# A change to a kernel

A Trainium2 kernel in raw Bass. Each change is traced through the code before it is run; then its result is given, and at the end why.

## The inputs

From the reference program:

~~~python
D_MODEL = 1024
BATCH = 1
SEQ = 1024
DEPTH = 1
DEC_BATCH = 1
DEC_SEQ = 32
PAST_LEN = 1024
CHUNK = 64
N_META = 16
HEAD_DIM = 64
FOX_HEADS = 8
SB_HEADS = 8
FOX_WIDTH = FOX_HEADS * HEAD_DIM
SB_WIDTH = SB_HEADS * HEAD_DIM
Q_BLOCK = 128
NORM_EPS = 1e-6
MASK_VALUE = -1e30
PEER_HEADS = 8
PEER_N_KEYS = 128
PEER_N_EXPERTS = PEER_N_KEYS * PEER_N_KEYS
PEER_DK = 256
PEER_HALF = PEER_DK // 2
PEER_TOPK = 16
PEER_BLOCK = 256
IN_SIZES = (FOX_WIDTH, FOX_WIDTH, FOX_WIDTH, FOX_HEADS, SB_WIDTH, SB_WIDTH, SB_WIDTH, D_MODEL, D_MODEL)
IN_WIDTH = sum(IN_SIZES)
SPLIT_POINTS = tuple(int(s) for s in np.cumsum(IN_SIZES)[:-1])
kernel_name = "gated_fox_stickbreak_peer_stream_step"
_drawn_inputs = setup_inputs
def setup_inputs(seed: int = 0) -> dict:
    key = jax.random.key(seed)
    ks = jax.random.split(key, 24)
    nrm = lambda k, shape, s=1.0: jax.random.normal(k, shape, jnp.float32) * s
    cache_len = N_META + PAST_LEN
    return {
        "x_prompt": nrm(ks[0], (BATCH, SEQ, D_MODEL)),
        "x_sample": nrm(ks[1], (DEC_BATCH, DEC_SEQ, D_MODEL)),
        "cache_fox_k": nrm(ks[2], (DEPTH, DEC_BATCH, cache_len, FOX_HEADS, HEAD_DIM)),
        "cache_fox_v": nrm(ks[3], (DEPTH, DEC_BATCH, cache_len, FOX_HEADS, HEAD_DIM)),
        "cache_fox_logf": jax.nn.log_sigmoid(2.0 + nrm(ks[4], (DEPTH, DEC_BATCH, cache_len, FOX_HEADS), 0.5)),
        "cache_sb_k": nrm(ks[5], (DEPTH, DEC_BATCH, cache_len, SB_HEADS, HEAD_DIM)),
        "cache_sb_v": nrm(ks[6], (DEPTH, DEC_BATCH, cache_len, SB_HEADS, HEAD_DIM)),
        "meta_tokens": nrm(ks[7], (N_META, D_MODEL)),
        "norm_mix": 1.0 + nrm(ks[8], (DEPTH, D_MODEL), 0.02),
        "w_in": nrm(ks[9], (DEPTH, D_MODEL, IN_WIDTH), D_MODEL ** -0.5),
        "b_forget": 2.0 + nrm(ks[10], (DEPTH, FOX_HEADS), 0.1),
        "fox_q_norm": 1.0 + nrm(ks[11], (DEPTH, HEAD_DIM), 0.02),
        "fox_k_norm": 1.0 + nrm(ks[12], (DEPTH, HEAD_DIM), 0.02),
        "w_o_fox": nrm(ks[13], (DEPTH, FOX_WIDTH, D_MODEL), FOX_WIDTH ** -0.5),
        "w_o_sb": nrm(ks[14], (DEPTH, SB_WIDTH, D_MODEL), SB_WIDTH ** -0.5),
        "w_out": nrm(ks[15], (DEPTH, D_MODEL, D_MODEL), D_MODEL ** -0.5),
        "norm_ffn": 1.0 + nrm(ks[16], (DEPTH, D_MODEL), 0.02),
        "w_peer_q": nrm(ks[17], (DEPTH, D_MODEL, PEER_HEADS * PEER_DK), D_MODEL ** -0.5),
        "peer_sub_keys_1": nrm(ks[18], (DEPTH, PEER_N_KEYS, PEER_HALF), PEER_HALF ** -0.5),
        "peer_sub_keys_2": nrm(ks[19], (DEPTH, PEER_N_KEYS, PEER_HALF), PEER_HALF ** -0.5),
        "expert_u": nrm(ks[20], (DEPTH, PEER_N_EXPERTS, D_MODEL), D_MODEL ** -0.5),
        "expert_v": nrm(ks[21], (DEPTH, PEER_N_EXPERTS, D_MODEL), PEER_HEADS ** -0.5),
    }
def setup_inputs(seed=0):
    import zlib
    import numpy as np
    out = dict(_drawn_inputs(seed))
    spreads = {}
    factors = {'cache_fox_logf': 74.27,
     'norm_mix': 2.693,
     'fox_q_norm': 5.33,
     'fox_k_norm': 3.129,
     'norm_ffn': 4.852}
    for name, (base, spread) in spreads.items():
        noise = np.random.default_rng([zlib.crc32(name.encode()), seed]).standard_normal(out[name].shape)
        drawn = base * np.exp(spread * noise) if base else spread * noise
        out[name] = __import__('jax').numpy.asarray(drawn.astype(out[name].dtype))
    for name, factor in factors.items():
        out[name] = (out[name] * factor).astype(out[name].dtype)
    return out
~~~

## The kernel

This version passes the check below. Parts that the changes do not touch are left out, as marked.

~~~python
from contextlib import ExitStack
import concourse.bass as bass
from concourse import mybir
F32 = mybir.dt.float32
F32R = mybir.dt.float32r
BF16 = mybir.dt.bfloat16
U32 = mybir.dt.uint32
ALU = mybir.AluOpType
ACT = mybir.ActivationFunctionType
AX = mybir.AxisListType
P = 128
D = 1024
KD = D // P
HEADS = 8
DH = 64
WID = HEADS * DH
META = 16
NP = META + 1024
NS = 32
PAST = META + 1024
KS = PAST + NS
T = NP + NS
TILES = -(-T // P)
LAST = T - (TILES - 1) * P
EPS = 1e-6
MASK = -1e30
KINDS = 2
BANK = 512
START = 1
NK = 128
TOPK = 16
PAIRS = HEADS // 2
PW = 2 * DH
LOT = 4
NU = 9
ND = 4
LOTS = NK // LOT
WAVES = (((0,),), ((1, 2),), ((3, 4),), ((5, 6),), ((7,), (8,)))
CHUNKS = 16
NW = 3
CW = 4 * BANK
def rows_of(t):
    return P if t < TILES - 1 else LAST
def query_rows(t):
    return P if t < TILES - 1 else NS
def row_parts(t):
    if t < TILES - 1:
        return [(0, 0, P, META + t * P)]
    return [(1, 0, NS, 0), (0, NS, META, 0)]
def positions(t):
    if t < TILES - 1:
        return [(0, P, META + t * P)]
    return [(0, NS, NP), (NS, META, 0)]
def store_rows(eng, dests, src, t, sem):
    parts = row_parts(t)
    for which, r0, n, at in parts:
        eng.dma_start(dests[which][at:at + n, :], src[r0:r0 + n, :]).then_inc(sem, 16)
    return 16 * len(parts)
class Chain:
    def __init__(self, eng, sem, base=0):
        self.eng, self.sem, self.base, self.n = eng, sem, base, 0
    def __call__(self, ins):
        self.n += 1
        ins.then_inc(self.sem, 1)
        self.eng.wait_ge(self.sem, self.base + self.n)
def project(nc, io, dram, keep, consts):
    cq = keep["cq"]
    ident = consts["ident"]
    CH = 10
    NST, NPS = 4, 4
    with ExitStack() as ctx:
        sb = lambda n, s, d=F32: ctx.enter_context(nc.sbuf_tensor(n, s, d))
        sem = lambda n: ctx.enter_context(nc.semaphore(n))
# ... lines 74 to 94 left out
        ps = [ctx.enter_context(nc.psum_tensor(f"ps{i}", [P, BANK], F32)) for i in range(NPS)]
        pt = [ctx.enter_context(nc.psum_tensor(f"pt{i}", [P, BANK], F32)) for i in range(2)]
        pf = ctx.enter_context(nc.psum_tensor("pf", [P, BANK], F32))
        pc = ctx.enter_context(nc.psum_tensor("pc", [P, BANK], F32))
# ... lines 99 to 130 left out
        QK = (0, 1, 3, 4)
# ... lines 132 to 146 left out
        with nc.Block() as block:
# ... lines 148 to 169 left out
            def _(pe):
                def forget():
                    pe.wait_ge(small_in, 96)
                    for t in range(TILES):
                        for k in range(KD):
                            mm = nc.tensor.matmul(pf[0:rows_of(t), t * HEADS:(t + 1) * HEADS],
                                                  xg[:, k, t * P:t * P + rows_of(t)], wff[:, k, :],
                                                  start=k == 0, stop=k == KD - 1)
                    mm.then_inc(ff_ready, 1)
                def turn(c, t):
                    n, r = turn_no[c, t], rows_of(t)
                    if c in (0, 1):
                        pe.wait_ge(normed, norm_no[c, t] + 1)
                    else:
                        pe.wait_ge(staged, tiles.index((c, t)) + 1)
                    if n >= 2:
                        pe.wait_ge(turned_out, n - 1)
                    slot = tiles.index((c, t)) % NST
                    for g in range(4):
                        mm = nc.tensor.transpose(pt[n % 2][:, g * P:g * P + r],
                                                 stage[0:r, slot, g * P:(g + 1) * P], ident[0:r, 0:r])
                    mm.then_inc(turned, 1)
                pe.wait_ge(xg_ready, KD)
                forget()
                for n, (c, t) in enumerate(tiles):
# ... lines 195 to 201 left out
                    mm.then_inc(proj_ready, 1)
                    if n and tiles[n - 1] in turn_no:
                        turn(*tiles[n - 1])
                pe.wait_ge(logf_ready, 1)
# ... lines 206 to 219 left out
            def _(act):
# ... lines 221 to 228 left out
                def root(c, t):
                    act.wait_ge(hms, norm_no[c, t] + 1)
                    nc.scalar.activation(hs[0:rows_of(t), 1, :], hs[0:rows_of(t), 0, :], ACT.Sqrt).then_inc(hrt, 1)
                def turn_out(c, t):
                    n, r = turn_no[c, t], rows_of(t)
                    act.wait_ge(turned, n + 1)
                    if n >= 2:
                        act.wait_ge(t_stored[n % 2], turn_stored[n - 2])
                    src = pt[n % 2][:].rearrange("p (g t) -> p g t", g=4)[:, :, 0:r]
                    dst = tst[:, n % 2, :].rearrange("p (g t) -> p g t", g=4)[:, :, 0:r]
                    nc.scalar.activation(dst, src, ACT.Copy, scale=DH ** -0.5 if c in (0, 3) else 1.0).then_inc(turned_out, 1)
                act.wait_ge(rstd_ready, 1)
                for n, (c, t) in enumerate(tiles):
# ... lines 242 to 250 left out
                    nc.scalar.activation(dst, ps[n % NPS][0:r, :], ACT.Sigmoid if c >= 6 else ACT.Copy,
                                         scale=rstd[0:r, t:t + 1]).then_inc(staged, 1)
                    if n and tiles[n - 1] in norm_no:
                        root(*tiles[n - 1])
                    if n >= 2 and tiles[n - 2] in turn_no:
                        turn_out(*tiles[n - 2])
                act.wait_ge(ffz_ready, 1)
# ... lines 258 to 322 left out
            def _(pool):
                def store_turned(c, t):
                    n, r = turn_no[c, t], rows_of(t)
                    pool.wait_ge(turned_out, n + 1)
                    for r0, w, at in positions(t):
                        pool.dma_start(scratch[c][:, at:at + w].rearrange("(g p) t -> p g t", p=P),
                                       tst[:, n % 2, :].rearrange("p (g t) -> p g t", g=4)[:, :, r0:r0 + w]).then_inc(t_stored[n % 2], 16)
                vs = 0
                for n, (c, t) in enumerate(tiles):
# ... lines 332 to 343 left out
                    if c >= 6:
                        pool.dma_start(dram["gates"][t * P:t * P + r, (c - 6) * BANK:(c - 5) * BANK],
                                       stage[0:r, n % NST, :]).then_inc(s_stored[n % NST], 16)
                    if n >= 2 and tiles[n - 2] in turn_no:
                        store_turned(*tiles[n - 2])
                pool.wait_ge(logf_ready, 1)
# ... lines 350 to 361 left out
def keys_of(t):
    return META + (t + 1) * P if t < TILES - 1 else KS
def key_blocks(t):
    if t < TILES - 1:
        return [(j, META + j * P, P) for j in range(t + 1)] + [(8, 0, META)]
    return [(j, META + j * P, P) for j in range(8)] + [(8, 0, META), (9, PAST, NS)]
def turn_groups(t):
    blocks = key_blocks(t)
    return [blocks[i:i + 4] for i in range(0, len(blocks), 4)]
class Plan:
    def __init__(self):
        self.units, self.pairs, self.cks = [], [], []
# ... lines 374 to 405 left out
        self.pair_last = [last(1, i) for i in range(len(self.pairs))]
        self.ck_last = [max(n for n, u in enumerate(self.units) if u[2] == i and u[-1] == 0) for i in range(len(self.cks))]
        self.pair_loaded, total = [], [0, 0]
        for i, (g, sub, hp) in enumerate(self.pairs):
            total[i % 2] += 16 * (12 if sub[0] == TILES - 1 else 8)
            self.pair_loaded.append(total[i % 2])
        self.tiles = [sum(subs, ()) for subs in WAVES]
        self.lots = {}
        for g in range(1, len(WAVES)):
            steps = [("attend", g, s) for s in range(self.end[g] - self.first[g])]
            steps += [("merge", g, s) for s in range(len(merge_steps(self.tiles[g])))]
            first, count = self.tiles[g - 1][0] * LOTS, len(self.tiles[g - 1]) * LOTS
            for i, step in enumerate(steps):
                self.lots[step] = range(first + i * count // len(steps), first + (i + 1) * count // len(steps))
        self.rest = range(self.tiles[-1][0] * LOTS, ALL_SLOTS // LOT)
    def on_dve(self, k):
        j = k % NK
        return j % LOT == 0 or (j % LOT == 1 and j // LOT % 2 == 1)
def merge_steps(tiles):
    steps = [("outputs",), ("y", 0), ("y", 1), ("merged",), ("h", 0), ("h", 1), ("norm",), ("turned",)]
    picks = [(hp, ti) for hp in range(PAIRS) for ti in range(len(tiles))]
    for h in range(HEADS):
        ready = [x for x in picks[:1] if x[0] < h // 2]
        steps.append(("queries", h, ready[0] if ready else None))
        picks = picks[len(ready):]
    steps += [("halves", x) for x in picks]
    return steps + [("experts", ti, part) for ti in range(len(tiles)) for part in range(EXPERT_PARTS)]
EXPERT_PARTS = 5
ALL_SLOTS = (TILES - 1) * NK + NK // 4
def tile_of(k):
    return min(k // NK, TILES - 1)
def slots_to(t):
    return (t + 1) * NK if t < TILES - 1 else ALL_SLOTS
def stream(nc, io, dram, keep, consts):
    plan = Plan()
# ... lines 441 to 445 left out
    with ExitStack() as ctx:
        sb = lambda n, s, d=F32: ctx.enter_context(nc.sbuf_tensor(n, s, d))
        sem = lambda n: ctx.enter_context(nc.semaphore(n))
# ... lines 449 to 452 left out
        diag = [sb(f"diag{i}", [P, P]) for i in range(ND)]
        rows_u = sb("rows_u", [P, 4, NK], U32)
        gw = sb("gw", [P, 4, NK])
        dots = [sb(f"dots{i}", [P, LOT]) for i in range(2)]
        gel = [sb(f"gel{i}", [P, LOT]) for i in range(2)]
        wgt = [sb(f"wgt{i}", [P, LOT]) for i in range(2)]
        skt = sb("skt", [P, 2, NK])
        o = [[sb(f"o{k}{i}", [P, WID]) for i in range(2)] for k in range(KINDS)]
        rows_pk = sb("rows_pk", [P, NK // 4], U32)
        gw_pk = sb("gw_pk", [P, NK // 4])
        sel = sb("sel", [P, NS])
        stat = sb("stat", [P, 2, 4])
# ... lines 465 to 494 left out
        qh = [carve(2, 2 * P) for _ in range(2)]
        rest = [carve(4, NK) for _ in range(2)]
        top = [carve(2, HEADS, TOPK) for _ in range(2)]
        idx = [carve(2, HEADS, TOPK).bitcast(U32) for _ in range(2)]
# ... lines 499 to 501 left out
        picked_e = carve(2, HEADS, TOPK)
        rows_f = carve(NK)
        sm = carve(2, HEADS)
        n2t = ot
# ... lines 506 to 508 left out
        pv = ctx.enter_context(nc.psum_tensor("pv", [P, D], F32))
        pb = ctx.enter_context(nc.psum_tensor("pb", [P, 6, BANK], F32))
# ... lines 511 to 548 left out
        def normed_row(t):
            return nr[t % 3] if t < TILES - 1 else nr[TILES % 3]
        def slot_index(k):
            t, j = tile_of(k), k - tile_of(k) * NK
            return rows_u[:, t % 4, j:j + 1] if t < TILES - 1 else rows_pk[:, j:j + 1]
        def lot_gates(b):
            t, j = tile_of(b * LOT), b * LOT - tile_of(b * LOT) * NK
            return gw[:, t % 4, j:j + LOT] if t < TILES - 1 else gw_pk[:, j:j + LOT]
        def wave_heads(g):
            return g * HEADS
        def banks_before(g):
            return PAIRS * plan.tiles[g][0]
# ... lines 561 to 570 left out
        with nc.Block() as block:
# ... lines 572 to 597 left out
                def load_ck(i):
                    g, sub, h = plan.cks[i]
                    if i >= 3:
                        sp.wait_ge(minimum, plan.kind_no[plan.ck_last[i - 3]] + 1)
                    w, r = keys_of(sub[-1]), query_rows(sub[0])
                    src = dram["c_p"] if sub[0] < TILES - 1 else dram["c_s"]
                    sp.dma_start(ck[i % 3][0:r, 0:w], src[h:h + 1, 0:w].to_broadcast([r, w])).then_inc(ck_in[i % 3], 16)
                def load_chunk(g, c):
                    n = g * CHUNKS + c
                    if n >= NW:
                        wait_chunk_used(sp, *divmod(n - NW, CHUNKS))
                    sp.dma_start(wring[n % NW], io["w_stream"][c]).then_inc(chunk_in[n % NW], 16)
# ... lines 610 to 647 left out
            def _(pool):
# ... lines 649 to 658 left out
                def store_tile(t):
                    r = query_rows(t)
                    pool.wait_ge(ended, t + 1)
                    dst = io["y_p"][t * P:(t + 1) * P, :] if t < TILES - 1 else io["y_s"]
                    pool.dma_start(dst, hb[0:r]).then_inc(y_stored, 16)
                def load_tile(t):
                    r = query_rows(t)
                    pool.wait_ge(h_stored, 16 * (plan.tiles[[t in x for x in plan.tiles].index(True)][-1] + 1))
                    if t:
                        pool.wait_ge(y_stored, 16 * t)
                    pool.dma_start(hb[0:r], dram["h"][t * P:t * P + r, :]).then_inc(h_in, 16)
                for k in range(slots):
                    t, j = tile_of(k), k - tile_of(k) * NK
                    if j == 0:
                        if t < TILES - 1:
# ... lines 674 to 676 left out
                    gather(k)
                    if j == 5 * LOT and t:
                        store_tile(t - 1)
                    if j == (12 if t < TILES - 1 else 7) * LOT:
                        load_tile(t)
                store_tile(TILES - 1)
                pool.wait_ge(y_stored, 16 * TILES)
            @block.tensor
            def _(pe):
                def scores(n):
                    g, pair, cki, hp, hh, t, ti, tj, k = plan.units[n]
                    r, w = query_rows(t), keys_of(t)
                    diag_at = w - r
                    half = slice(hh * DH, (hh + 1) * DH)
                    pe.wait_ge(pair_in[pair % 2], plan.pair_loaded[pair])
                    for m, c0, c1 in plan.pieces[n]:
                        if m >= 3:
                            kind, count = plan.taken[m - 3]
                            pe.wait_ge(piece_taken[kind], count)
                        masked = c1 > diag_at
                        mm = nc.tensor.matmul(pb[0:r, m % 3, 0:c1 - c0], qt[k][pair % 2][half, tj * P:tj * P + r],
                                              kt[k][pair % 2][half, c0:c1], start=True, stop=not masked)
                        if masked:
                            m0 = max(diag_at, c0)
                            mm = nc.tensor.matmul(pb[0:r, m % 3, m0 - c0:c1 - c0], ident_b[:, 0:r],
                                                  masks[:, k, m0 - diag_at:c1 - diag_at], start=False, stop=True)
                        mm.then_inc(scored, 1)
                def turn(n, group):
                    g, pair, cki, hp, hh, t, ti, tj, k = plan.units[n]
                    r = query_rows(t)
                    i, blocks = plan.turns[n][group]
                    if group == 0:
                        pe.wait_ge(probs, n + 1)
                    if i >= 2:
                        pe.wait_ge(turned_out, i - 1)
                    for j, (slot, c0, w) in enumerate(blocks):
                        mm = nc.tensor.transpose(pb[0:w, 3 + i % 2, j * P:j * P + r], prob[k][plan.kind_no[n] % 2][0:r, c0:c0 + w],
                                                 ident[0:r, 0:r])
                    mm.then_inc(turned, 1)
                def values(n):
                    g, pair, cki, hp, hh, t, ti, tj, k = plan.units[n]
                    r = query_rows(t)
                    pe.wait_ge(turned_out, plan.turns[n][-1][0] + 1)
                    if n:
                        pe.wait_ge(o_out, n)
                    blocks = key_blocks(t)
                    for j, (slot, c0, w) in enumerate(blocks):
                        mm = nc.tensor.matmul(po[0:r], probt[n % 2][0:w, slot, 0:r],
                                              vt[k][pair % 2][0:w, slot, hh * DH:(hh + 1) * DH],
                                              start=j == 0, stop=j == len(blocks) - 1)
                    mm.then_inc(summed_up, 1)
                def background(b):
                    t = tile_of(b * LOT)
                    for k in range(b * LOT, (b + 1) * LOT):
                        if plan.on_dve(k):
                            continue
                        n = pe_slots[k]
                        first, last = pe_slots[t * NK], pe_slots[slots_to(t)] - 1
                        if n == first and t:
                            pe.wait_ge(ended, t)
                        pe.wait_ge(uv_in[k % NU], 16 * (k // NU + 1))
                        pe.wait_ge(diag_made, n + 1)
                        for c in range(2):
                            mm = nc.tensor.matmul(pv[:, c * BANK:(c + 1) * BANK], diag[n % ND][:],
                                                  uv[k % NU][:, 1, c * BANK:(c + 1) * BANK], start=n == first, stop=n == last)
                        mm.then_inc(valued, 1)
                def fold():
                    pe.wait_ge(sel_made, 1)
                    pe.wait_ge(closed, TILES)
                    for c in range(2):
                        mm = nc.tensor.matmul(pb[0:NS, c, :], sel[:], held[(TILES - 1) % 2][:, c * BANK:(c + 1) * BANK], start=True, stop=True)
                    mm.then_inc(folded, 1)
                def beside(step):
                    for b in plan.lots.get(step, ()):
                        if b:
                            background(b - 1)
                def attend(g):
                    n0, units = plan.first[g], plan.end[g] - plan.first[g]
                    for s in range(-2, units + 2):
                        turns = len(plan.turns[n0 + s - 1]) if 0 < s <= units else 0
                        for i in range(turns):
                            turn(n0 + s - 1, i)
                        if s + 2 < units:
                            scores(n0 + s + 2)
                        if 2 <= s:
                            values(n0 + s - 2)
                        if 0 <= s < units:
                            beside(("attend", g, s))
                def merge(g):
                    tiles = plan.tiles[g]
                    nt = len(tiles)
                    width = sum(query_rows(t) for t in tiles)
                    chunk = lambda c: g * CHUNKS + c
                    def turn_outputs():
                        pe.wait_ge(o_out, plan.end[g])
                        for ti, t in enumerate(tiles):
                            r = query_rows(t)
                            if ti:
                                pe.wait_ge(ot_out, t)
                            for k in range(KINDS):
                                for f in range(4):
                                    mm = nc.tensor.transpose(pturn[:, k * 4 + f, 0:r], o[k][ti][0:r, f * P:(f + 1) * P], ident[0:r, 0:r])
                            mm.then_inc(o_turned, 1)
                    def project_outputs(c):
                        pe.wait_ge(ot_out, tiles[-1] + 1)
                        for k in range(KINDS):
                            n = chunk(c * 2 + k)
                            pe.wait_ge(chunk_in[n % NW], 16 * (n // NW + 1))
                            for ti, t in enumerate(tiles):
                                r = query_rows(t)
                                if c and k == 0:
                                    pe.wait_ge(merged, 2 * tiles[0] + ti + 1)
                                for f in range(4):
                                    mm = nc.tensor.matmul(pb[0:r, ti * 2 + k, :], ot[:, k * 4 + f, ti * P:ti * P + r],
                                                          wring[n % NW][:, f * BANK:(f + 1) * BANK], start=f == 0, stop=f == 3)
                                if k:
                                    mm.then_inc(y_ready, 1)
                            if k == 0:
                                mm.then_inc(chunk_used, 1)
                    def turn_merged():
                        for ti, t in enumerate(tiles):
                            r = query_rows(t)
                            pe.wait_ge(merged, 2 * tiles[0] + nt + ti + 1)
                            if ti:
                                pe.wait_ge(mt_out, t)
                            for f in range(KD):
                                mm = nc.tensor.transpose(pturn[:, f, 0:r], gate[ti][0:r, 0, f * P:(f + 1) * P], ident[0:r, 0:r])
                            mm.then_inc(m_turned, 1)
                    def project_merged(c):
                        pe.wait_ge(mt_out, tiles[-1] + 1)
                        for half in range(2):
                            n = chunk(4 + c * 2 + half)
                            pe.wait_ge(chunk_in[n % NW], 16 * (n // NW + 1))
                            for ti, t in enumerate(tiles):
                                r = query_rows(t)
                                for f in range(4):
                                    mm = nc.tensor.matmul(pb[0:r, ti * 2 + c, :], mt[:, half * 4 + f, ti * P:ti * P + r],
                                                          wring[n % NW][:, f * BANK:(f + 1) * BANK],
                                                          start=half == 0 and f == 0, stop=half == 1 and f == 3)
                                if half:
                                    mm.then_inc(h_ready, 1)
                            if half == 0:
                                mm.then_inc(chunk_used, 1)
                    def turn_normed():
                        for ti, t in enumerate(tiles):
                            r = query_rows(t)
                            pe.wait_ge(nr_ready, t + 1)
                            if ti:
                                pe.wait_ge(n2_out, t)
                            for f in range(KD):
                                mm = nc.tensor.transpose(pturn[:, f, 0:r], nr[t % 3][0:r, f * P:(f + 1) * P], ident[0:r, 0:r])
                            mm.then_inc(n_turned, 1)
                    def queries(h):
                        n = chunk(8 + h)
                        if h == 0:
                            pe.wait_ge(n2_out, tiles[-1] + 1)
                        pe.wait_ge(chunk_in[n % NW], 16 * (n // NW + 1))
                        if h >= 2:
                            pe.wait_ge(q_out, wave_heads(g) + h - 1)
                        for half in range(2):
                            for f in range(KD):
                                mm = nc.tensor.matmul(pb[:, 4 + h % 2, half * 2 * P:half * 2 * P + width],
                                                      wring[n % NW][:, (f * 2 + half) * P:(f * 2 + half + 1) * P], n2t[:, f, 0:width],
                                                      start=f == 0, stop=f == KD - 1)
                        mm.then_inc(q_ready, 1)
                    def scores_of(h):
                        pe.wait_ge(q_out, wave_heads(g) + h + 1)
                        for ti, t in enumerate(tiles):
                            r = query_rows(t)
                            i = h // 2 * nt + ti
                            if h % 2 == 0 and i >= 4:
                                pe.wait_ge(s_used, banks_before(g) + i - 3)
                            for half in range(2):
                                mm = nc.tensor.matmul(pb[0:r, i % 4, (h % 2 * 2 + half) * P:(h % 2 * 2 + half + 1) * P],
                                                      qh[h % 2][:, half, ti * P:ti * P + r], skt[:, half, :], start=True, stop=True)
                            if h % 2:
                                mm.then_inc(s_ready, 1)
                        if h % 2 == 0:
                            mm.then_inc(s_made, 1)
                    for s, step in enumerate(merge_steps(tiles)):
                        if step[0] == "outputs":
                            turn_outputs()
                        elif step[0] == "y":
                            project_outputs(step[1])
                        elif step[0] == "merged":
                            turn_merged()
                        elif step[0] == "h":
                            project_merged(step[1])
                        elif step[0] == "turned":
                            turn_normed()
                        elif step[0] == "queries":
                            h = step[1]
                            queries(h)
                            if h:
                                scores_of(h - 1)
                            if h == HEADS - 1:
                                scores_of(h)
                        beside(("merge", g, s))
                pe.wait_ge(sk_in, 32)
                for g in range(len(WAVES)):
                    attend(g)
                    merge(g)
                for b in plan.rest:
                    background(b - 1)
                background(plan.rest[-1])
                fold()
            @block.scalar
            def _(act):
                step = Chain(act, act_step)
                def magnitudes(n):
                    g, pair, cki, hp, hh, t, ti, tj, k = plan.units[n]
                    r, w, i = query_rows(t), keys_of(t), plan.kind_no[n]
                    if k == 0:
                        return
                    if i >= 2:
                        before = plan.unit_of[1, i - 2]
                        act.wait_ge(turned, plan.turns[before][-1][0] + 1)
                        act.wait_ge(exponent, i - 1)
                    z, mag = prob[1][i % 2], low[i % 2]
                    for m, c0, c1 in plan.pieces[n]:
                        act.wait_ge(scored, m + 1)
                        nc.scalar.activation(z[0:r, c0:c1], pb[0:r, m % 3, 0:c1 - c0], ACT.Copy)
                        nc.scalar.activation(mag[0:r, c0:c1], pb[0:r, m % 3, 0:c1 - c0], ACT.Abs).then_inc(piece_taken[1], 1)
                    act.wait_ge(piece_taken[1], plan.taken[plan.pieces[n][-1][0]][1])
                    step(nc.scalar.activation(mag[0:r, 0:w], mag[0:r, 0:w], ACT.Exp, scale=-1.0))
                    nc.scalar.activation(mag[0:r, 0:w], mag[0:r, 0:w], ACT.Ln, bias=1.0).then_inc(magnitude, 1)
                def probabilities(n):
                    g, pair, cki, hp, hh, t, ti, tj, k = plan.units[n]
                    r, w, i = query_rows(t), keys_of(t), plan.kind_no[n]
                    p = prob[k][i % 2][0:r, 0:w]
                    if k == 0:
                        act.wait_ge(minimum, i + 1)
                        nc.scalar.activation(p, p, ACT.Exp, scale=-1.0, bias=stat[0:r, i % 2, 0:1],
                                             accum_out=stat[0:r, i % 2, 1:2]).then_inc(probs, 1)
                    else:
                        act.wait_ge(exponent, i + 1)
                        nc.scalar.activation(p, p, ACT.Exp).then_inc(probs, 1)
                def turn_out(n):
                    r = query_rows(plan.units[n][5])
                    if n >= 2:
                        act.wait_ge(summed_up, n - 1)
                    for i, blocks in plan.turns[n]:
                        act.wait_ge(turned, i + 1)
                        whole = [slot for slot, c0, w in blocks if w == P]
                        copies = [(j, slot, w) for j, (slot, c0, w) in enumerate(blocks) if w < P]
                        src = pb[:, 3 + i % 2, :].rearrange("p (j q) -> p j q", q=P)
                        if whole:
                            ins = nc.scalar.activation(probt[n % 2][:, whole[0]:whole[-1] + 1, 0:r], src[:, 0:len(whole), 0:r], ACT.Copy)
                        for j, slot, w in copies:
                            ins = nc.scalar.activation(probt[n % 2][0:w, slot, 0:r], src[0:w, j, 0:r], ACT.Copy)
                        ins.then_inc(turned_out, 1)
                def take_output(n):
                    g, pair, cki, hp, hh, t, ti, tj, k = plan.units[n]
                    r, i, h = query_rows(t), plan.kind_no[n], hp * 2 + hh
                    if k == 0:
                        act.wait_ge(inverted, i + 1)
                    act.wait_ge(summed_up, n + 1)
                    nc.scalar.activation(o[k][ti][0:r, h * DH:(h + 1) * DH], po[0:r], ACT.Copy,
                                         scale=1.0 if k else stat[0:r, i % 2, 2:3]).then_inc(o_out, 1)
                def diagonals(b):
                    act.wait_ge(weighted, b + 1)
                    for k in range(b * LOT, (b + 1) * LOT):
                        if plan.on_dve(k):
                            continue
                        n = pe_slots[k]
                        if n >= ND:
                            act.wait_ge(valued, n - ND + 1)
                        nc.scalar.activation(diag[n % ND][:], ident[:], ACT.Copy,
                                             scale=wgt[b % 2][:, k % LOT:k % LOT + 1]).then_inc(diag_made, 1)
                def gelus(b):
                    act.wait_ge(dotted, (b + 1) * LOT)
                    if b >= 2:
                        act.wait_ge(weighted, b - 1)
                    nc.scalar.activation(gel[b % 2][:], dots[b % 2][:], ACT.Gelu).then_inc(gelu, 1)
                def ahead(step):
                    for b in list(plan.lots.get(step, ()))[:1]:
                        if b:
                            diagonals(b - 1)
                def behind(step):
                    for i, b in enumerate(plan.lots.get(step, ())):
                        if i:
                            diagonals(b - 1)
                        gelus(b)
                def attend(g):
                    n0, units = plan.first[g], plan.end[g] - plan.first[g]
                    nc.scalar.preload_act_table_set("natural_log_exp_and_others")
                    for s in range(-2, units + 2):
                        inside = 0 <= s < units
                        if inside:
                            ahead(("attend", g, s))
                        if 0 < s <= units:
                            turn_out(n0 + s - 1)
                        if 0 <= s + 1 < units:
                            magnitudes(n0 + s + 1)
                        if inside:
                            probabilities(n0 + s)
                            behind(("attend", g, s))
                            if plan.lots.get(("attend", g, s), ()):
                                nc.scalar.preload_act_table_set("natural_log_exp_and_others")
                        if s >= 2:
                            take_output(n0 + s - 2)
                def merge(g):
                    tiles = plan.tiles[g]
                    width = sum(query_rows(t) for t in tiles)
                    def take_outputs():
                        for ti, t in enumerate(tiles):
                            r = query_rows(t)
                            act.wait_ge(o_turned, t + 1)
                            nc.scalar.activation(ot[:, :, ti * P:ti * P + r], pturn[:, :, 0:r], ACT.Copy).then_inc(ot_out, 1)
                    def take_merged():
                        for ti, t in enumerate(tiles):
                            r = query_rows(t)
                            act.wait_ge(m_turned, t + 1)
                            nc.scalar.activation(mt[:, :, ti * P:ti * P + r], pturn[:, :, 0:r], ACT.Copy).then_inc(mt_out, 1)
                    def norm():
                        for ti, t in enumerate(tiles):
                            r = query_rows(t)
                            act.wait_ge(h_added, 2 * tiles[0] + len(tiles) + ti + 1)
                            if t >= 3:
                                act.wait_ge(dotted, slots_to(t - 3))
                            row = nr[t % 3][0:r]
                            nc.scalar.activation(row, xh[ti][0:r], ACT.Square, accum_out=st[0:r, 0:1]).then_inc(h_sq, 1)
                            act.wait_ge(h_ms, t + 1)
                            nc.scalar.activation(st[0:r, 2:3], st[0:r, 1:2], ACT.Sqrt).then_inc(h_rt, 1)
                            act.wait_ge(h_rs, t + 1)
                            nc.scalar.activation(row, xh[ti][0:r], ACT.Copy, scale=st[0:r, 3:4]).then_inc(h_normed, 1)
                    def take_normed():
                        for ti, t in enumerate(tiles):
                            r = query_rows(t)
                            act.wait_ge(n_turned, t + 1)
                            nc.scalar.activation(n2t[:, :, ti * P:ti * P + r], pturn[:, :, 0:r], ACT.Copy).then_inc(n2_out, 1)
                    def take_queries(h):
                        act.wait_ge(q_ready, wave_heads(g) + h + 1)
                        if h >= 2 and h % 2 == 0:
                            act.wait_ge(s_made, g * PAIRS + h // 2)
                        if h >= 2 and h % 2:
                            act.wait_ge(s_ready, banks_before(g) + h // 2 * len(tiles))
                        nc.scalar.activation(qh[h % 2][:, :, 0:width], pb[:, 4 + h % 2, :].rearrange("p (a q) -> p a q", a=2)[:, :, 0:width],
                                             ACT.Copy).then_inc(q_out, 1)
                    for s, step in enumerate(merge_steps(tiles)):
                        ahead(("merge", g, s))
                        if step[0] == "outputs":
                            take_outputs()
                        elif step[0] == "merged":
                            take_merged()
                        elif step[0] == "norm":
                            norm()
                        elif step[0] == "turned":
                            take_normed()
                        elif step[0] == "queries":
                            take_queries(step[1])
                        elif step[0] == "experts" and step[2] == EXPERT_PARTS - 2:
                            t = tiles[step[1]]
                            r = query_rows(t)
                            act.wait_ge(shifted, t + 1)
                            nc.scalar.activation(ex[0:r], ex[0:r], ACT.Exp).then_inc(expd, 1)
                        behind(("merge", g, s))
                for g in range(len(WAVES)):
                    attend(g)
                    merge(g)
                for b in plan.rest:
                    diagonals(b - 1)
                    gelus(b)
                diagonals(plan.rest[-1])
            @block.vector
            def _(dve):
                step = Chain(dve, dve_step)
                count = [0]
                def mark(ins):
                    ins.then_inc(picked, 1)
                    count[0] += 1
                    return count[0]
                def invert(n):
                    g, pair, cki, hp, hh, t, ti, tj, k = plan.units[n]
                    if k:
                        return
                    r, i = query_rows(t), plan.kind_no[n]
                    dve.wait_ge(probs, n + 1)
                    nc.vector.reciprocal(stat[0:r, i % 2, 2:3], stat[0:r, i % 2, 1:2]).then_inc(inverted, 1)
                def exponents(n):
                    g, pair, cki, hp, hh, t, ti, tj, k = plan.units[n]
                    r, w, i, h = query_rows(t), keys_of(t), plan.kind_no[n], hp * 2 + hh
                    p = prob[k][i % 2]
                    if k == 0:
                        dve.wait_ge(ck_in[cki % 3], 16 * (cki // 3 + 1))
                        if i >= 2:
                            dve.wait_ge(turned, plan.turns[plan.unit_of[0, i - 2]][-1][0] + 1)
                        for m, c0, c1 in plan.pieces[n]:
                            dve.wait_ge(scored, m + 1)
                            nc.vector.scalar_tensor_tensor(out=p[0:r, c0:c1], in0=ck[cki % 3][0:r, c0:c1], scalar=cq[0:r, t, h:h + 1],
                                                           in1=pb[0:r, m % 3, 0:c1 - c0], op0=ALU.subtract,
                                                           op1=ALU.subtract).then_inc(piece_taken[0], 1)
                        dve.wait_ge(piece_taken[0], plan.taken[plan.pieces[n][-1][0]][1])
                        nc.vector.tensor_reduce(stat[0:r, i % 2, 0:1], p[0:r, 0:w], AX.X, ALU.min).then_inc(minimum, 1)
                    else:
                        dve.wait_ge(magnitude, i + 1)
                        z, mag = p[0:r, 0:w], low[i % 2][0:r, 0:w]
                        step(nc.vector.scalar_tensor_tensor(out=mag, in0=z, scalar=0.0, in1=mag, op0=ALU.max, op1=ALU.add))
                        step(nc.vector.tensor_tensor_scan(soft[0:r, 0:w][:, ::-1], ones[0:r, 0:1].to_broadcast([r, w]), mag[:, ::-1], 0.0,
                                                          ALU.mult, ALU.add))
                        nc.vector.tensor_tensor(z, z, soft[0:r, 0:w], ALU.subtract).then_inc(exponent, 1)
                def dot(b):
                    row = normed_row(tile_of(b * LOT))
                    for k in range(b * LOT, (b + 1) * LOT):
                        dve.wait_ge(uv_in[k % NU], 16 * (k // NU + 1))
                        u = uv[k % NU][:, 0, :]
                        nc.vector.tensor_tensor_reduce(out=u, in0=u, in1=row[:], scale=1.0, scalar=0.0, op0=ALU.mult, op1=ALU.add,
                                                       accum_out=dots[b % 2][:, k % LOT:k % LOT + 1]).then_inc(dotted, 1)
                def weigh(b):
                    t = tile_of(b * LOT)
                    w = wgt[b % 2]
                    dve.wait_ge(gelu, b + 1)
                    if b >= 2:
                        dve.wait_ge(diag_made, pe_slots[(b - 1) * LOT])
                        dve.wait_ge(summed, dve_slots[(b - 1) * LOT])
                    nc.vector.tensor_tensor(w[:], gel[b % 2][:], lot_gates(b), ALU.mult).then_inc(weighted, 1)
                    dve.wait_ge(weighted, b + 1)
                    if b * LOT - t * NK == LOT and t:
                        close(t - 1)
                    for k in range(b * LOT, (b + 1) * LOT):
                        if not plan.on_dve(k):
                            continue
                        n, v = dve_slots[k], uv[k % NU][:, 1, :]
                        if n:
                            dve.wait_ge(summed, n)
                        if k % NK == 0:
                            nc.vector.tensor_scalar(held[t % 2][:], v, w[:, k % LOT:k % LOT + 1], None, ALU.mult).then_inc(summed, 1)
                        else:
                            nc.vector.scalar_tensor_tensor(out=held[t % 2][:], in0=v, scalar=w[:, k % LOT:k % LOT + 1], in1=held[t % 2][:],
                                                           op0=ALU.mult, op1=ALU.add).then_inc(summed, 1)
                def close(t):
                    dve.wait_ge(h_in, 16 * (t + 1))
                    dve.wait_ge(summed, dve_slots[slots_to(t)])
                    nc.vector.tensor_tensor(hb[:], hb[:], held[t % 2][:], ALU.add).then_inc(closed, 1)
                    dve.wait_ge(closed, t + 1)
                    dve.wait_ge(valued, pe_slots[slots_to(t)])
                    nc.vector.tensor_tensor(hb[:], hb[:], pv[:], ALU.add).then_inc(ended, 1)
                def close_samples():
                    t = TILES - 1
                    row = held[t % 2]
                    dve.wait_ge(valued, pe_slots[ALL_SLOTS])
                    dve.wait_ge(summed, dve_slots[ALL_SLOTS])
                    nc.vector.tensor_tensor(row[:], row[:], pv[:], ALU.add).then_inc(closed, 1)
                    dve.wait_ge(h_in, 16 * TILES)
                    dve.wait_ge(folded, 1)
                    nc.vector.tensor_tensor(hb[0:NS].rearrange("p (c n) -> p c n", c=2), hb[0:NS].rearrange("p (c n) -> p c n", c=2),
                                            pb[0:NS, 0:2, :], ALU.add).then_inc(ended, 1)
                def lots(step):
                    for b in plan.lots.get(step, ()):
                        dot(b)
                        weigh(b)
                def attend(g):
                    n0, units = plan.first[g], plan.end[g] - plan.first[g]
                    for s in range(-2, units + 2):
                        inside = 0 <= s < units
                        if 0 < s <= units:
                            invert(n0 + s - 1)
                        if 0 <= s + 1 < units:
                            exponents(n0 + s + 1)
                        if inside:
                            lots(("attend", g, s))
                def top16(values, scores, left, index):
                    rows = range(len(values))
                    first = [mark(nc.vector.max(values[i][:, 0:8], scores[i])) for i in rows]
                    taken = []
                    for i in rows:
                        dve.wait_ge(picked, first[i])
                        mark(nc.vector.max_index(index[i][:, 0:8], values[i][:, 0:8], scores[i]))
                        taken.append(mark(nc.vector.match_replace(left[i], values[i][:, 0:8], scores[i], -3.0e38)))
                    second = []
                    for i in rows:
                        dve.wait_ge(picked, taken[i])
                        second.append(mark(nc.vector.max(values[i][:, 8:16], left[i])))
                    for i in rows:
                        dve.wait_ge(picked, second[i])
                        last = mark(nc.vector.max_index(index[i][:, 8:16], values[i][:, 8:16], left[i]))
                    return last
                def pick_halves(g, hp, ti):
                    t = plan.tiles[g][ti]
                    r = query_rows(t)
                    i = hp * len(plan.tiles[g]) + ti
                    dve.wait_ge(s_ready, banks_before(g) + i + 1)
# ... lines 1159 to 1164 left out
                def pick_experts(t, ti, part):
# ... lines 1166 to 1187 left out
                    else:
                        numbers(r, 1)
                        last = mark(nc.vector.scalar_tensor_tensor(out=rows_f[0:r], in0=picked_e[0:r, 0].rearrange("p h k -> p (h k)"),
                                                                   scalar=float(NK), in1=picked_e[0:r, 1].rearrange("p h k -> p (h k)"),
                                                                   op0=ALU.mult, op1=ALU.add))
                        dve.wait_ge(picked, last)
# ... lines 1194 to 1203 left out
                def numbers(r, i):
# ... lines 1205 to 1211 left out
                    dve.wait_ge(picked, last)
                def merge(g):
                    tiles = plan.tiles[g]
                    def merge_rows(c):
                        cols = slice(c * BANK, (c + 1) * BANK)
                        for ti, t in enumerate(tiles):
                            r = query_rows(t)
                            dve.wait_ge(gates_in[ti], 16 * (g + 1 if ti == 0 else g))
                            dve.wait_ge(y_ready, 2 * tiles[0] + c * len(tiles) + ti + 1)
                            for k in range(KINDS):
                                ins = nc.vector.tensor_tensor(gate[ti][0:r, k, cols], gate[ti][0:r, k, cols], pb[0:r, ti * 2 + k, :], ALU.mult)
                                if k == 0:
                                    ins.then_inc(dve_step, 1)
                                    step.n += 1
                            step(ins)
                            nc.vector.tensor_tensor(gate[ti][0:r, 0, cols], gate[ti][0:r, 0, cols], gate[ti][0:r, 1, cols],
                                                    ALU.add).then_inc(merged, 1)
                    def add_rows(c):
                        cols = slice(c * BANK, (c + 1) * BANK)
                        for ti, t in enumerate(tiles):
                            r = query_rows(t)
                            dve.wait_ge(x_in[ti], 16 * (g + 1 if ti == 0 else g))
                            dve.wait_ge(h_ready, 2 * tiles[0] + c * len(tiles) + ti + 1)
                            nc.vector.tensor_tensor(xh[ti][0:r, cols], xh[ti][0:r, cols], pb[0:r, ti * 2 + c, :], ALU.add).then_inc(h_added, 1)
                    def norm():
                        dve.wait_ge(g_in, 16 * (g + 1))
                        for ti, t in enumerate(tiles):
                            r = query_rows(t)
                            dve.wait_ge(h_sq, t + 1)
                            nc.vector.tensor_scalar(st[0:r, 1:2], st[0:r, 0:1], 1.0 / D, EPS, ALU.mult, ALU.add).then_inc(h_ms, 1)
                            dve.wait_ge(h_rt, t + 1)
                            nc.vector.reciprocal(st[0:r, 3:4], st[0:r, 2:3]).then_inc(h_rs, 1)
                            dve.wait_ge(h_normed, t + 1)
                            nc.vector.tensor_tensor(nr[t % 3][0:r], nr[t % 3][0:r], g_row[0:r], ALU.mult).then_inc(nr_ready, 1)
                    for s, name in enumerate(merge_steps(tiles)):
                        if name[0] == "y":
                            merge_rows(name[1])
                        elif name[0] == "h":
                            add_rows(name[1])
                        elif name[0] == "norm":
                            norm()
                        elif name[0] == "queries" and name[2]:
                            pick_halves(g, *name[2])
                        elif name[0] == "halves":
                            pick_halves(g, *name[1])
                        elif name[0] == "experts":
                            pick_experts(tiles[name[1]], name[1], name[2])
                        lots(("merge", g, s))
                step(nc.vector.memset(ones[:], 1.0))
                nc.vector.tensor_reduce(sel[:], ident[:].rearrange("p (s t) -> p t s", s=4), AX.X, ALU.add).then_inc(sel_made, 1)
                for g in range(len(WAVES)):
                    attend(g)
                    merge(g)
                for b in plan.rest:
                    dot(b)
                    weigh(b)
                close_samples()
def constants(nc, consts):
    with ExitStack() as ctx:
        made = ctx.enter_context(nc.semaphore("made"))
# ... lines 1272 to 1286 left out
def build(nc, io):
# ... lines 1288 to 1291 left out
    dram = {n: nc.dram_tensor(f"scratch_{n}", list(s), F32, kind="Internal").ap() for n, s in dram.items()}
    consts, keep = {}, {}
    with ExitStack() as ctx:
        def sb(group, n, s, d=F32):
            group[n] = ctx.enter_context(nc.sbuf_tensor(n, s, d))
# ... lines 1297 to 1304 left out
OUTPUTS = [
# ... lines 1306 to 1313 left out
def kernel(**inputs):
# ... lines 1315 to 1340 left out
    io = {n: nc.dram_tensor(n, list(v.shape), mybir.dt.from_np(v.dtype), kind="ExternalInput").ap() for n, v in arrays.items()}
    for n, shape, _ in OUTPUTS:
        io[n] = nc.dram_tensor(f"out_{n}", list(shape), F32, kind="ExternalOutput").ap()
# ... lines 1344 to 1347 left out
~~~

## The check

Each version is built for the chip and then run in the instruction-level simulator with its race detector on. The run must end, and the outputs must be finite and agree with the reference within bounds. A version can fail by a data race, a semaphore race, a deadlock, NaN or inf, wrong values, a read of memory that it has not written, or a refusal by the build. The simulator fills memory that was never written with NaN and refuses most reads of bytes that still belong to an earlier tile.

## Change 1, to the kernel above

~~~diff
--- before.py
+++ after.py
@@ -746,13 +746,18 @@
                     for c in range(2):
                         mm = nc.tensor.matmul(pb[0:NS, c, :], sel[:], held[(TILES - 1) % 2][:, c * BANK:(c + 1) * BANK], start=True, stop=True)
                     mm.then_inc(folded, 1)
-                def beside(step):
-                    for b in plan.lots.get(step, ()):
+                def in_front(step):
+                    for b in list(plan.lots.get(step, ()))[:1]:
                         if b:
                             background(b - 1)
+                def behind(step):
+                    for b in list(plan.lots.get(step, ()))[1:]:
+                        background(b - 1)
                 def attend(g):
                     n0, units = plan.first[g], plan.end[g] - plan.first[g]
                     for s in range(-2, units + 2):
+                        if 0 <= s < units:
+                            in_front(("attend", g, s))
                         turns = len(plan.turns[n0 + s - 1]) if 0 < s <= units else 0
                         for i in range(turns):
                             turn(n0 + s - 1, i)
@@ -761,7 +766,7 @@
                         if 2 <= s:
                             values(n0 + s - 2)
                         if 0 <= s < units:
-                            beside(("attend", g, s))
+                            behind(("attend", g, s))
                 def merge(g):
                     tiles = plan.tiles[g]
                     nt = len(tiles)
@@ -854,6 +859,7 @@
                         if h % 2 == 0:
                             mm.then_inc(s_made, 1)
                     for s, step in enumerate(merge_steps(tiles)):
+                        in_front(("merge", g, s))
                         if step[0] == "outputs":
                             turn_outputs()
                         elif step[0] == "y":
@@ -871,7 +877,7 @@
                                 scores_of(h - 1)
                             if h == HEADS - 1:
                                 scores_of(h)
-                        beside(("merge", g, s))
+                        behind(("merge", g, s))
                 pe.wait_ge(sk_in, 32)
                 for g in range(len(WAVES)):
                     attend(g)
@@ -1091,7 +1097,7 @@
                         dve.wait_ge(summed, dve_slots[(b - 1) * LOT])
                     nc.vector.tensor_tensor(w[:], gel[b % 2][:], lot_gates(b), ALU.mult).then_inc(weighted, 1)
                     dve.wait_ge(weighted, b + 1)
-                    if b * LOT - t * NK == LOT and t:
+                    if b * LOT == t * NK and t:
                         close(t - 1)
                     for k in range(b * LOT, (b + 1) * LOT):
                         if not plan.on_dve(k):
~~~

### Trace

1. The diff, hunk by hunk.
 - Hunk 1 (tensor queue): `beside(step)` is replaced by `in_front(step)`, which issues `background(b - 1)` for the first lot of a step, and `behind(step)`, for the other lots. In `attend`, `in_front` is placed before `turn`. Touched: `pv`, `diag`, `uv`, and waits on `ended`, `uv_in`, `diag_made`, with increments of `valued`.
 - Hunk 2: `attend` ends its step with `behind`.
 - Hunks 3 and 4: `merge` calls `in_front` at the head of a step and `behind` at its tail.
 - Hunk 5 (vector queue): `close(t - 1)` moves from the second lot of tile t to its first. Touched: `hb`, `held`, `pv`, `closed`, `ended`, `valued`, `summed`, `h_in`.

2. Are all lots still issued once, in order? The step's list splits as `[:1]` and `[1:]`. Lot b = 0 keeps its `if b` guard in `in_front`. `behind` has no guard, but its b is at least 1. The concatenated order is that of `beside`, so the increments of `valued` keep their numbering. `beside` was called only in the two replaced places; the rest loop calls `background` directly. No name is left dangling.

3. Where do tile starts fall? Let B = 32t be the first lot of tile t. Wave 2 has 2 tiles × 8 heads × 2 kinds = 32 attend steps, taking a unit per tile, head and kind (`Plan.__init__` is partly left out). `merge_steps` gives 8 + 8 + 2 + 10 = 28, since 6 of 8 picks ride on queries. So 60 steps carry 64 lots from 32. Step i starts at 32 + 64i//60. Step 0 starts at lot 32. Step 30 starts at 32 + 32 = 64. Waves 3 and 4 have the same form: 96 and 128, 160 and 192. Every B in the waves is the first lot of its step. The rest loop holds 224 and 256.

4. Does the moved `close(t - 1)` deadlock the vector queue? In `weigh(B)` it waits `valued >= pe_slots[slots_to(t - 1)]`, all tensor slots through lot B-1. Those of lot B-1 come from `background(B - 1)`, issued by `in_front` in the very step of lot B. It waits `uv_in`, which `dot(B - 1)` has already met, and `diag_made`. The latter comes from `diagonals(B - 1)`, which the scalar queue issues in `ahead` at the head of that step, needing `weighted >= B` from `weigh(B - 1)`. Inside `diagonals`, `valued >= n - ND + 1` refers to a slot 4 back, in this or an earlier background. No edge leads back to `weigh(B)`. At b = 224 and 256 the rest loops pair `background(b - 1)` with `diagonals(b - 1)` ahead of `gelus(b)`, so these close as well.

5. Does the first slot of a new tile block the tensor queue? `background(B)` waits `ended >= t` and is now at the head of the step of lot B+1, before the turns the scalar queue needs. With `close` left at lot B+1 that would be circular if B+1 headed its step. Now `ended` reaches t in `weigh(B)`. For wave 2, t = 2: `weigh(64)` runs in step 30; step 31 starts at 32 + 33 = 65, so `background(64)` heads step 31 and its wait on `ended` is met by step 30's vector work. That work needs `background(63)`, headed in step 30. The two hunks fit together.

6. Can an ordinary `in_front` block main work that its own diagonals need? In attend step s, `ahead` precedes `turn_out(n0 + s - 1)` on the scalar queue. The scalar queue must first finish step s-1: `turn_out(s-2)` needs turns from tensor step s-1, `magnitudes(s)` needs scores issued in tensor step s-2, and `take_output(s-3)` needs values from tensor step s-1. All precede the new position. The vector queue's step s-1 contains `exponents(s)`, with scores also from s-2, and earlier lots. In merge, picks and norms of step s-1 read tensor work of step s-1 or before: the pick at queries h = 2 needs `scores_of(1)`, issued in that same step's main part, ahead of the next `in_front`.

7. Non-first lots: `background(b - 1)` stays at the tail as before. A lot b in the same step as b-1 needs, for its last slot 4b+3, ring slot 4b-6, in lot b-2. That lot's background is the entry for b-1 and is now no later than before. `gather` is left out, so its exact waits are not shown.

8. Is the pool queue part of a cycle? `close(t - 1)` needs `h_in >= 16t`, from `load_tile(t - 1)` at j = 48 of tile t-1, which waits `y_stored >= 16(t - 1)`. `store_tile(t - 2)` sits at j = 20 of that tile and waits `ended >= t - 1`, now reached at lot 32(t-1), earlier than before. For tile 8, `store_tile(7)` is at j = 20 and `load_tile(8)` at j = 28, after `ended >= 8` from `weigh(256)`. The 32 packed slots cover both positions.

9. Data order on `pv`: the matmul for slot 32·4+1 is the first tensor slot of tile 1 (j = 1, lot parity 0) and carries `start`. It waits `ended >= 1`, raised by the addition that read `pv`. That addition waits for every `valued` of tile 0. The Trainium skill's page on PSUM calls simultaneous access to one bank by two engines an error; both directions are fenced here. Background and main work use separate `pv` and `pb`, so their exchange disturbs no accumulation group.

10. Does `close` read a complete `held`? It waits `summed >= dve_slots[slots_to(t - 1)]`, and all these were issued by `weigh(B - 1)` and before. Slot k = t·NK then writes `held[t % 2]`, the other buffer, after `close`. The addition of `pv` waits `closed >= t`, so the read-after-write of `hb` is fenced; the Trainium skill's VectorE page warns that the pipeline drain alone does not provide that. Counts at the end: `closed` 8 then 9, matching `fold`'s `TILES`; `ended` 9, matching the last store.

11. Did `valued` silently order main tensor work of a step before somebody's overwrite? Buffers main work reads have own signals: `prob` by `turned`, `probt` by `summed_up`, `qh` by `s_made`/`s_ready`, `ot` reused as `n2t` through `h_ready` and the norm chain. The waits in `load_pair` and `wait_chunk_used` are left out, so this remains a small doubt. Main work itself now follows at least as many waits as before.

12. Weighing: no fault found. The riskiest new access is the early read of `pv` in `close(t - 1)` at lot B, closed by `dve.wait_ge(valued, pe_slots[slots_to(t)])` and fed by `in_front` in the same step. The early tensor wait on `ended` is closed by `if b * LOT == t * NK and t`. The forecast is that the run ends with the same values.

Verdict before the run: it passes the check (chance of passing: 91 in 100).

### Result

The version passed the check. It also gave the right result on a Trainium2 chip.

## Why change 1 passed

A near version deadlocked:

~~~text
DeadlockException: Deadlock detected!
simulate(): machine quiescent with 8 timeline(s) still parked — deadlock:
  Core 0: PE waits for DVE, DVE waits for ACT, ACT waits for PE.
  Core 0: PE is stuck at I-8674 (EventSemaphore, just before kernel.py:740): ended (Sem212) is 0 and must be >= 1. DVE I-21296 (TensorTensor, kernel.py:1119) would add 1, but comes 5 instructions after I-21288, where DVE is stuck; 8 more instructions would add to it.
[cut]
~~~

From that version to this one:

~~~diff
--- before.py
+++ after.py
@@ -1098,5 +1098,5 @@
                     nc.vector.tensor_tensor(w[:], gel[b % 2][:], lot_gates(b), ALU.mult).then_inc(weighted, 1)
                     dve.wait_ge(weighted, b + 1)
-                    if b * LOT - t * NK == LOT and t:
+                    if b * LOT == t * NK and t:
                         close(t - 1)
                     for k in range(b * LOT, (b + 1) * LOT):
~~~

The weak point is the tensor queue's wait `pe.wait_ge(ended, t)`, which the change moves to the head of a step. For t = 1, `background(32)` belongs to lot 33. Wave 2 spreads 64 lots over 60 steps, so lot 33 heads step 1, ahead of that step's `turn` and `scores`. The line that keeps this right is `if b * LOT == t * NK and t:`. It runs `close(0)` in `weigh(32)`, in step 0, whose tensor work is already issued. From the tensor queue `close(0)` in turn needs only `valued` through lot 31, which `in_front` issues at the head of step 0.

The near version closed one lot later, in `weigh(33)`, inside step 1. Its message shows the cycle. PE is stuck with `ended` at 0 where 1 is needed. DVE I-21296, the addition that raises it, lies behind the stuck I-21288. DVE waits for ACT, and ACT waits for PE. The message does not name the inner waits. Likely ACT is in step 1's `turn_out`, waiting for `turned`, with `gelus(33)` behind it, and DVE waits for that result. The "8 more instructions" fit nine increments of `ended`, one per tile. The rule comes from the code: each queue issues in order, so the close must not depend on work placed behind the wait for it.

The trace in hindsight. The forecast was right. Step 5 decided it: it named the circle that would arise with `close` left at lot B+1, and the near version's message shows that circle. Step 4 closed the other direction, from `close` to `background(B - 1)`. The recount agrees: 28 merge steps, 60 in all, lot 64 at step 30, lot 65 at step 31, rest lots 224 to 263, `closed` and `ended` at 9. Step 3's 32 attend steps rested on the partly omitted `Plan.__init__`. Steps 7 and 11 left doubts on `gather`, `load_pair` and `wait_chunk_used`; the simulator pass settles them for the checker, and the chip run gave the right result.

To carry over. When background work on one queue moves to the head of a step, find each wait it carries and check that its increment does not depend on work that the same queue now issues behind that wait. Here the tile's close had to move one lot earlier together with the tensor queue's wait on `ended`.
